# A change to a kernel

A Trainium2 kernel in Tile for eight cores. Each change is traced through the code before it is run; then its result is given, and at the end why.

## The inputs

From the reference program:

~~~python
D_MODEL = 1024
BATCH = 1
SEQ = 256
DEPTH = 2
GRID_W = 64
Q_BLOCK = 128
HEAD_DIM = 64
ROPE_THETA = 10000.0
RMS_EPS = 1e-6
LN_EPS = 1e-5
A_HEADS = 4
A_KV_HEADS = 2
B_HEADS = 4
NA_WIN_H = 8
NA_WIN_W = 16
C_HEADS = 4
C_NOPE = 64
C_ROPE = 32
C_V = 64
C_Q_RANK = 192
C_KV_RANK = 128
D_CH = 256
CONV_W = 31
N_BRANCH = 4
MIX_W = 256
D_FF = 2816
N_EXPERTS = 8
TOP_K = 2
D_FF_EXPERT = 3584
ALPHA = (2 * DEPTH) ** 0.25
BETA = (8 * DEPTH) ** -0.25
D_IN = ((A_HEADS + 2 * A_KV_HEADS) * HEAD_DIM + 3 * B_HEADS * HEAD_DIM
        + C_Q_RANK + C_KV_RANK + C_ROPE + 2 * D_CH + N_BRANCH * D_MODEL)
kernel_name = 'hybrid_gated_encoder_block'
~~~

The reference program's inputs, by name, type and shape, before any split over the cores:

~~~text
x: bfloat16 [1, 256, 1024]
ln_in_g: bfloat16 [1024]
ln_in_b: bfloat16 [1024]
w_in: bfloat16 [2, 1024, 6240]
a_q_norm: bfloat16 [2, 64]
a_k_norm: bfloat16 [2, 64]
b_rpb: bfloat16 [2, 4, 15, 31]
c_q_norm: bfloat16 [2, 192]
c_kv_norm: bfloat16 [2, 128]
c_w_uq: bfloat16 [2, 192, 384]
c_w_ukv: bfloat16 [2, 128, 512]
d_conv_w: bfloat16 [2, 31, 1, 256]
d_conv_b: bfloat16 [2, 256]
d_ln_g: bfloat16 [2, 256]
d_ln_b: bfloat16 [2, 256]
w_branch: bfloat16 [2, 4, 256, 1024]
w_out: bfloat16 [2, 1024, 1024]
ln_mix_g: bfloat16 [2, 1024]
ln_mix_b: bfloat16 [2, 1024]
ffn_w1: bfloat16 [1, 1024, 2816]
ffn_w3: bfloat16 [1, 1024, 2816]
ffn_w2: bfloat16 [1, 2816, 1024]
moe_router: bfloat16 [1, 1024, 8]
moe_w1: bfloat16 [1, 8, 1024, 3584]
moe_w3: bfloat16 [1, 8, 1024, 3584]
moe_w2: bfloat16 [1, 8, 3584, 1024]
ln_ffn_g: bfloat16 [2, 1024]
ln_ffn_b: bfloat16 [2, 1024]
~~~

## The kernel

This version passes the check below. Parts that the changes do not touch are left out, as marked.

~~~python
import contextlib
import numpy as np
import ml_dtypes
from concourse import mybir, bass
AF = mybir.ActivationFunctionType
OP = mybir.AluOpType
AX = mybir.AxisListType
BF = mybir.dt.bfloat16
F32 = mybir.dt.float32
HF = mybir.dt.float16
U32 = mybir.dt.uint32
GROUPS = [list(range(8))]
AXES = ("core_a", "core_b", "hbm")
ALPHA = 4.0 ** 0.25
NCH = 11
def input_shard_spec():
    return {
        "w_branch": (None, None, None, AXES),
        "w_out": (None, AXES, None),
        "ffn_w1": (None, None, AXES),
        "ffn_w3": (None, None, AXES),
        "ffn_w2": (None, AXES, None),
        "moe_w1": (None, AXES, None, None),
        "moe_w3": (None, AXES, None, None),
        "moe_w2": (None, AXES, None, None),
    }
def _consts():
# ... lines 28 to 39 left out
    st = np.clip(p % 64 - 8, 0, 48)
# ... lines 41 to 44 left out
    iota = np.tile(p[None, :] + 1, (128, 1))
    c["cb"] = np.concatenate([np.eye(128), d64, d32, e, j8, mneg], 1).astype(bf)
    c["cb2"] = np.concatenate([tri, iota], 1).astype(bf)
    def rope(rot):
        t = np.arange(256)
        nf = rot // 4
        inv = (10000.0 ** (-np.arange(nf, dtype=np.float32) / nf)).astype(np.float32)
        ang = np.concatenate([(t // 64)[:, None] * inv, (t % 64)[:, None] * inv], -1).astype(np.float32)
        cs, sn = np.cos(ang).T, np.sin(ang).T
        d = np.arange(rot)
        cosd = cs[d // 2]
        sind = sn[d // 2] * np.where(d % 2 == 0, -1.0, 1.0)[:, None]
        return cosd, sind
    ca, sa = rope(64)
    cc, sc = rope(32)
    eps = np.tile(np.array([128e-6, 128e-6, 192e-6, 128e-6], np.float32) / 256.0, (128, 1))
# ... lines 61 to 70 left out
    c["eid"] = np.tile(np.arange(8, dtype=np.float32)[:, None], (1, 128))
    return c
def kernel(tc, ins, outs):
    nc = tc.nc
    V, A, G, T, SY = nc.vector, nc.scalar, nc.gpsimd, nc.tensor, nc.sync
    E = mybir.EngineType
# ... lines 77 to 80 left out
    K = {k: nc.inline_tensor(v, name="c_" + k) for k, v in _consts().items()}
    with contextlib.ExitStack() as es:
        def pool(name, bufs, fn=tc.sbuf_pool):
            return es.enter_context(fn(name=name, bufs=bufs))
# ... lines 85 to 88 left out
        sb = pool("sb", 1)
# ... lines 90 to 94 left out
        def P(dtype=F32, n=512, name="ps"):
            return psp.tile([128, n], dtype, tag="ps", name=name)
        def mm(out, l, r, st=True, sp=True):
            return T.matmul(out, l, r, start=st, stop=sp)
        anchor = [None]
        def load(out, in_):
            i = SY.dma_start(out=out, in_=in_)
            if anchor[0] is not None:
                tc.add_manual_dep(i.ins, anchor[0].ins.name,
                                  mybir.DependencyInfo(mybir.DependencyClass.Sync, mybir.DependencyReason.DATA))
                anchor[0] = None
            return i
        queue = []
        def put(cost, *fs):
            queue.append((cost, fs))
        def issue(budget, after=None):
            if after is not None and queue and queue[0][0] <= budget:
                anchor[0] = after
            while queue and queue[0][0] <= budget:
                cost, fs = queue.pop(0)
                budget -= cost
                for f in fs:
                    f()
        wsrc = cst.tile([128, 256], BF, name="wsrc")
        V.memset(wsrc[:], 1.0)
        wzero = cst.tile([128, 128], BF, name="wzero")
        V.memset(wzero[:], 0.0)
        wdst = pwp.tile([128, 512], F32, name="wdst")
        def warm(n):
            for _ in range(n):
                mm(wdst[:, 0:256], wsrc[:, 0:128], wsrc[:])
        A.preload_act_table_set("natural_log_exp_and_others")
        L = [dict(), dict()]
        def q_mix_crit(l):
            d = L[l]
            src = ins["w_in"][l].rearrange("(k p) f -> p k f", p=128)
            def alloc():
                d["Wm"] = wp.tile([128, 8, 1024], BF, tag="wm", name="wm")
            def ld(dst, n, off):
                return lambda: load(d["Wm"][:, :, dst:dst + n], src[:, :, bass.ds(off, n)])
            def first():
                alloc()
                ld(256, 64, 1632 + h * 64)()
# ... lines 138 to 141 left out
        def swap_cols(l):
            Wm = L[l]["Wm"]
            for dst, srcc, n in ((800, 768, 32), (64, 0, 64), (192, 128, 64)):
                o = Wm[:, :, dst:dst + n].rearrange("p k (i two) -> p k i two", two=2)
                i = Wm[:, :, srcc:srcc + n].rearrange("p k (i two) -> p k i two", two=2)
                for a in range(2):
                    if l == 0:
                        A.activation(o[:, :, :, a], i[:, :, :, 1 - a], AF.Copy)
                    else:
                        V.tensor_copy(o[:, :, :, a], i[:, :, :, 1 - a])
        def q_mix_rest(l):
            d = L[l]
            src = ins["w_in"][l].rearrange("(k p) f -> p k f", p=128)
            def g(n):
                def f():
                    if n == 0:
                        d["Wg"] = wp.tile([128, 8, 4, 128], BF, tag="wg", name="wg")
                    load(d["Wg"][:, :, n, :], src[:, :, bass.ds(2144 + n * 1024 + pid * 128, 128)])
                return f
            def b(n):
                def f():
                    if n == 0:
                        d["wb"] = wp.tile([128, 2, 4, 128], BF, tag="wb", name="wb")
                    load(d["wb"][(n % 2) * 64:(n % 2) * 64 + 64, n // 2, :, :],
                         ins["w_branch"][l, n].rearrange("(h p) f -> p h f", p=64))
                return f
            def o():
                d["wo"] = wp.tile([128, 1024], BF, tag="wo", name="wo")
                load(d["wo"][:], ins["w_out"][l])
            return [g(0), g(2), g(1), g(3), b(0), b(1), b(2), b(3), o]
        def q_small(l):
            d = L[l]
            uq = cst.tile([128, 2, 128], BF, name=f"uq{l}")
            ukv = cst.tile([128, 128], BF, name=f"ukv{l}")
            gq = cst.tile([128, 3], BF, name=f"gq{l}")
            dv = cst.tile([64, 3], BF, name=f"dv{l}")
            wcv = cst.tile([31, 64], BF, name=f"wcv{l}")
            tb = cst.tile([128, 4, 64], BF, name=f"tb{l}")
            d.update(uq=uq, ukv=ukv, gq=gq, dv=dv, wcv=wcv, tb=tb)
            s = ins["c_w_uq"][l]
            cw = ins["d_conv_w"][l, :, 0, :]
            rp = ins["b_rpb"][l]
            lst = [
                lambda: load(wcv[:], cw[:, bass.ds(h * 64, 64)]),
                lambda: load(uq[:, 0, 0:96], s[64:192, bass.ds(h * 96, 96)]),
                lambda: load(uq[64:128, 1, 0:96], s[0:64, bass.ds(h * 96, 96)]),
                lambda: load(ukv[:], ins["c_w_ukv"][l][:, bass.ds(h * 128, 128)]),
                lambda: load(gq[:, 0:1], ins["c_q_norm"][l, 64:192].unsqueeze(1)),
                lambda: load(gq[64:128, 1:2], ins["c_q_norm"][l, 0:64].unsqueeze(1)),
                lambda: load(gq[:, 2:3], ins["c_kv_norm"][l].unsqueeze(1)),
            ]
            for i, nm in enumerate(("d_conv_b", "d_ln_g", "d_ln_b")):
                lst.append(lambda i=i, nm=nm: load(dv[:, i:i + 1], ins[nm][l][bass.ds(h * 64, 64)].unsqueeze(1)))
            for r in range(2):
                base = rp.offset + (h * 15 + 7 - qb * 2 - r) * 31 - 48
                lst.append(lambda r=r, base=base: load(tb[r * 64:r * 64 + 64, :, :],
                                                       bass.AP(rp.tensor, base, [[1, 64], [31, 4], [1, 64]])))
            return lst
        xt = chp.tile([128, 2, 1024], BF, tag="ch", name="xt")
# ... lines 201 to 203 left out
        identf = cst.tile([128, 128], F32, name="identf")
        cb = cst.tile([128, 640], BF, name="cb")
        load(identf[:], K["identf"][:])
        lin = cst.tile([16, 128], BF, name="lin")
# ... lines 208 to 210 left out
        cf = cst.tile([128, 516], F32, name="cf")
        csq = cst.tile([128, 128], F32, name="csq")
        ga = cst.tile([64, 4], BF, name="ga")
        selpar = cst.tile([8, 64], F32, name="selpar")
        crit = q_mix_crit(0)
        small = q_small(0)
        lnv = cst.tile([48, 128], BF, name="lnv")
# ... lines 218 to 234 left out
        ident = cst.tile([128, 128], HF, name="ident")
# ... lines 236 to 238 left out
        fw1 = fwp.tile([128, 8, 352], BF, tag="fw1", name="fw1")
        fw3 = fwp.tile([128, 8, 352], BF, tag="fw3", name="fw3")
        fw2 = fwp.tile([128, 3, 1024], BF, tag="fw2", name="fw2")
        put(1.46, *r0[4:8])
        put(0.8, r0[8])
        def ldf(w, nm, hf):
            return lambda: load(w[:, 4 * hf:4 * hf + 4, :], ins[nm][0, hf * 512:hf * 512 + 512].rearrange("(k p) f -> p k f", p=128))
# ... lines 246 to 266 left out
        rt = cst.tile([128, 8, 8], BF, name="rt")
        eid = cst.tile([128, 1], F32, name="eid")
        fgb = cst.tile([128, 2, 256], BF, name="fgb")
        cb2 = cst.tile([128, 256], BF, name="cb2")
        blk = cst.tile([128, 128], F32, name="blk")
        def ldm():
            load(rt[:], ins["moe_router"][0].rearrange("(k p) e -> p k e", p=128))
            load(eid[:], K["eid"][bass.ds(pid, 1)].rearrange("o p -> p o"))
            load(cb2[:], K["cb2"][:])
            for i, nm in enumerate(("ln_ffn_g", "ln_ffn_b")):
                load(fgb[:, i, :], bass.AP(ins[nm][1].tensor, ins[nm][1].offset, [[0, 32], [256, 4], [1, 256]]))
            load(blk[:], nc.inline_tensor(_blk(), name="c_blk")[:])
# ... lines 279 to 282 left out
        NG = 14
        def slots():
            for _ in range(NCH):
                yield chp.tile([128, 2048], BF, tag="ch", name="c")[:]
            w = wp.tile([128, 4, 2048], BF, tag="wm", name="wm")
            for i in range(4):
                yield w[:, i, :]
            w = wp.tile([128, 2, 2048], BF, tag="wg", name="wg")
            for i in range(2):
                yield w[:, i, :]
            for nm, sz in (("fw1", 2816), ("fw3", 2816), ("fw2", 3072)):
                yield fwp.tile([128, sz], BF, tag=nm, name=nm)[:, 0:2048]
            w = wp.tile([128, 4, 2048], BF, tag="wm", name="wm")
            for i in range(4):
                yield w[:, i, :]
            w = wp.tile([128, 2, 2048], BF, tag="wg", name="wg")
            for i in range(2):
                yield w[:, i, :]
            while True:
                yield chp.tile([128, 2048], BF, tag="ch", name="c")[:]
        sl = slots()
        wch = [[None] * 3 for _ in range(NG)]
        def ldc(g, j, hf):
            def f():
                if hf == 0:
                    wch[g][j] = next(sl).rearrange("p (k f) -> p k f", k=8 if j < 2 else 2)
                t = wch[g][j]
                if j == 2:
                    load(t[:, hf:hf + 1, :], m2[:, g * 2 + hf:g * 2 + hf + 1, :])
                else:
                    load(t[:, hf * 4:hf * 4 + 4, :], (m1, m3)[j][:, hf * 4:hf * 4 + 4, g * 256:g * 256 + 256])
            return f
# ... lines 315 to 318 left out
        def cconst(name, v, shape=(128, 1), dt=F32):
            t = cst.tile(list(shape), dt, name=name)
            V.memset(t[:], v)
            return t
        e5 = cconst("e5", 1e-5)
        e1 = cconst("e1", 1.0)
        e0 = cconst("e0", 0.0)
        ones = cconst("ones", 1.0, (128, 128), BF)
        onesk = cconst("onesk", 1.0 / 1024.0, (128, 128), BF)
        def small_consts():
            V.tensor_copy(ident[:], identb)
            pg = P()
            mm(pg[:, 0:4], esw, ga[:])
            g2 = cst.tile([128, 4], F32, name="g2")
            V.tensor_copy(g2[:], pg[:, 0:4])
            d32f = cst.tile([128, 64], F32, name="d32f")
            V.tensor_copy(d32f[:], d32)
            return g2, d32f
        def prep_taps(l):
            d = L[l]
            wcf = cst.tile([128, 16], F32, name=f"wcf{l}")
# ... lines 340 to 345 left out
            diag = cst.tile([128, 16, 64], BF, name="diag", tag="diag")
# ... lines 347 to 349 left out
        def prep_rope(l):
            cs = cst.tile([128, 384], F32, name="csg", tag="csg")
            V.tensor_scalar(out=cs[:, 0:256], in0=csa, scalar1=g2[:, l:l + 1], scalar2=8.0 * 2.0 ** 0.5 / 16.0, op0=OP.mult, op1=OP.mult)
            V.tensor_scalar(out=cs[:, 256:384], in0=csa[:, bass.ds(qb * 128, 128)], scalar1=g2[:, 2 + l:3 + l], scalar2=2.0 ** 0.5 / 16.0, op0=OP.mult, op1=OP.mult)
            L[l]["cs"] = cs
        def prep_small(l):
            d = L[l]
            V = G if l == 0 else nc.vector
            gqf = cst.tile([128, 3], F32, name=f"gqf{l}")
# ... lines 359 to 362 left out
            CD = F32 if l == 0 else HF
            WD = F32 if l == 0 else BF
            uqg = cst.tile([128, 2, 128], WD, name=f"uqg{l}")
# ... lines 366 to 374 left out
            if l == 0:
                ukvg = cst.tile([128, 128], F32, name=f"ukvg{l}")
                V.tensor_copy(ukvg[:], ukv[:])
            dvf = cst.tile([64, 3], F32, name=f"dvf{l}")
# ... lines 379 to 381 left out
        def rsqrt(out, in_, eps):
            A.activation(out, in_, AF.Ln, bias=eps)
            A.activation(out, out, AF.Exp, scale=-0.5)
        def sigmoid(out, in_):
            A.activation(out, in_, AF.Exp, scale=-1.0)
            A.activation(out, out, AF.Ln, bias=e1[0:out.shape[0]])
            A.activation(out, out, AF.Exp, scale=-1.0)
        def gather(out_ap, in_ap, pattern):
            with tc.collective(replica_groups=GROUPS, shared_outs=[out_ap], sems=1) as cc:
                (recv,) = cc.sems
                inc = cc.remote_dma_broadcast_einops(out_ap, in_ap, remote_sem=recv, repeat=pattern)
                cc.wait_inc(recv, inc, acquire=[out_ap])
        def all_to_all(in_ap, pattern, tag="big"):
            rx = s2.tile([128, 8, 256], HF, tag=tag, name="rx")
            with tc.collective(replica_groups=GROUPS, shared_outs=[rx[:]], sems=1) as cc:
                (recv,) = cc.sems
                inc = cc.remote_dma_broadcast_einops(rx[:], in_ap, remote_sem=recv, rearrange=pattern)
                cc.wait_inc(recv, inc, acquire=[rx[:]])
            return rx
        def add_slots(rx):
            pz = [P() for _ in range(2)]
            for i in range(2):
                for r in range(8):
                    mm(pz[i][:, 0:128], ident[:], rx[:, r, i * 128:i * 128 + 128], r == 0, r == 7)
            return [p_[:, 0:128] for p_ in pz]
        def add_res(z, pz, res):
            for i in range(2):
                V.tensor_tensor(out=z[:, i * 128:i * 128 + 128], in0=pz[i], in1=res[:, i * 128:i * 128 + 128], op=OP.add)
        kB_ = cst.tile([128, 384], HF, name="kB")
        G.memset(kB_[64:128, :], 0.0)
        upad_ = cst.tile([64, 288], HF, name="upad")
        G.memset(upad_[:], 0.0)
        L[0].update(kB=kB_, upad=upad_)
        for l in range(2):
            L[l]["cC"] = cst.tile([128, 512], F32 if l == 0 else HF, name=f"cC{l}")
            G.memset(L[l]["cC"][0:64, 384:512], 0.0)
        st_in = sb.tile([128, 2, 6], F32, name="st_in")
        mv = sb.tile([128, 2, 3], F32, name="mv_in")
        rsn = sb.tile([128, 2], F32, name="rsn_in")
        xns = [chp.tile([128, 1024], F32, tag="ch", name="xn") for _ in range(2)]
        junk = chp.tile([128, 2, 1024], BF, tag="ch", name="junk")
        linf = cst.tile([128, 2, 8], F32, name="linf")
# ... lines 424 to 427 left out
        rsqrt(rsn[:, 0:1], mv[:, 0, 1:2], e5[:])
        V.tensor_scalar(out=junk[:, 1, :], in0=xt[:, 1, :], scalar1=1.0 / 1024.0, scalar2=0.0, op0=OP.mult, op1=OP.add, accum_out=mv[:, 1, 0:1])
        V.scalar_tensor_tensor(out=mv[:, 1, 2:3], in0=mv[:, 1, 0:1], scalar=mv[:, 1, 0:1], in1=mv[:, 1, 1:2], op0=OP.mult, op1=OP.subtract)
        A.activation(rsn[:, 1:2], mv[:, 1, 2:3], AF.Ln, bias=e5[:], scale=-1.0)
        A.activation(rsn[:, 1:2], rsn[:, 1:2], AF.Exp, scale=-0.5)
        warm(20)
        plin = P()
        mm(plin[:, 0:16], lin[:], cb[0:16, 0:16])
# ... lines 436 to 440 left out
        xT = s2.tile([128, 8, 256], HF, name="xT")
        xL = chp.tile([128, 8, 256], HF, tag="ch", name="xL")
        xfs = [chp.tile([128, 4, 256], F32, tag="ch", name="xf") for _ in range(2)]
        pts = [psp.tile([128, 2, 256], F32, tag="ps", name="pt") for _ in range(4)]
        for t in range(2):
            for c in range(8):
                T.transpose(pts[c // 2][:, c % 2, t * 128:t * 128 + 128], xns[t][:, c * 128:c * 128 + 128], identf[:])
        warm(12)
        for q in range(4):
            for k in range(2):
                c = q * 2 + k
                o, i = xfs[c // 4][:, c % 4, :], pts[q][:, k, :]
                if q % 2 == 0:
                    A.activation(o, i, AF.Identity, scale=linf[:, 0, c:c + 1], bias=linf[:, 1, c:c + 1])
                else:
                    V.tensor_scalar(out=o, in0=i, scalar1=linf[:, 0, c:c + 1], scalar2=linf[:, 1, c:c + 1], op0=OP.mult, op1=OP.add)
            if q % 2:
                V.tensor_copy(xT[:, 2 * q - 2:2 * q + 2, :].rearrange("p c t -> p (c t)")[:, 0:512], xfs[q // 2][:, 0:2, :].rearrange("p c t -> p (c t)"))
                A.activation(xT[:, 2 * q:2 * q + 2, :], xfs[q // 2][:, 2:4, :], AF.Copy)
        xo0 = sb.tile([128, 8, 128], HF, name="xo")
# ... lines 461 to 465 left out
        xoL = sb.tile([128, 8, 128], HF, name="xoL")
        V.tensor_copy(xoL[:], xL[:, :, bass.ds(qb * 128, 128)])
        def cut(ap):
            return ap.rearrange("p (r t) -> p r t", t=32)
        lnf = cst.tile([128, 48], HF, name="lnf")
        def prep_ln():
            pl = P()
            mm(pl[:, 0:48], lnv[:], cb[0:48, 0:48])
            V.tensor_copy(lnf[:], pl[:, 0:48])
        def banks(c2):
            return [P() for _ in range(2 if c2 == 3 else 1)]
        def half(pf, i):
            return pf[1][:, 0:256] if i and len(pf) == 2 else pf[0][:, i * 256:i * 256 + 256]
        def evac(fp, pf, c2):
            o = fp[:].rearrange("p s (c t) -> p s c t", t=32)[:, :, c2 * 2:c2 * 2 + 2, :]
            if c2 == 3:
                for i in range(2):
                    src = pf[i][:, 0:256].rearrange("p (s t) -> p s t", t=32)
                    a_ = A.activation(o[:, :, i, :], src, AF.Copy) if i == 0 else V.tensor_copy(o[:, :, i, :], src)
                return a_
            i = pf[0][:].rearrange("p (i s t) -> p s i t", i=2, t=32)
            if c2 % 2 == 0:
                return A.activation(o, i, AF.Copy)
            return V.tensor_copy(o, i)
        def prep_gain(j):
            gb = s2.tile([128, 2, 8, 32], HF, name="gb")
            for i in range(2):
                c0 = (i * 3 + j) * 8
                G.tensor_copy(gb[:, i, :, :], lnf[:, c0:c0 + 8].unsqueeze(2).to_broadcast([128, 8, 32]))
            return gb
        def sum_ln(fp, res, j, gb, aq, during):
            rx = all_to_all(fp[:], "R p S n -> S p R n")
            during()
            pz = add_slots(rx)
            z = sb.tile([128, 256], HF, name="z")
            zsq = sb.tile([128, 256], BF, name="zsq")
            add_res(z, pz, res)
            for i in range(2):
                cs_ = slice(i * 128, i * 128 + 128)
                V.tensor_tensor(out=zsq[:, cs_], in0=z[:, cs_], in1=z[:, cs_], op=OP.mult)
            warm(2)
            pst, psm = P(), P()
            for c in range(8):
                mm(psm[:, 0:32], onesk[:], z[:, c * 32:c * 32 + 32], c == 0, c == 7)
            for c in range(8):
                mm(pst[:, 32:64], onesk[:], zsq[:, c * 32:c * 32 + 32], c == 0, c == 7)
            warm(33 if j != 1 else 11)
            def bc(ap):
                return ap.unsqueeze(1).to_broadcast([128, 8, 32])
            mn = sb.tile([128, 32], HF, name="mn")
            vr = sb.tile([128, 32], F32, name="mv")
# ... lines 517 to 519 left out
            rs = sb.tile([128, 32], HF, name="rs")
            A.activation(vr[:], vr[:], AF.Ln, bias=e5[:])
            A.activation(rs[:], vr[:], AF.Exp, scale=-0.5)
            u = sb.tile([128, 8, 32], HF, name="u")
            z3 = z[:].rearrange("p (c t) -> p c t", t=32)
# ... lines 525 to 527 left out
            xb = sb.tile([128, 8, 32], HF, name="xb")
            a_ = V.tensor_tensor(out=xb[:], in0=u[:], in1=gb[:, 1], op=OP.add)
            if j == 1:
                return xb, a_
            issue(aq, a_)
            xG = s2.tile([128, 8, 256], HF, name="xT")
            gather(xG[:], xb[:].rearrange("p c t -> p (c t)"), "R p f -> S p R f")
            resn = s2.tile([128, 256], F32, name="ax")
            G.tensor_scalar(out=resn[:], in0=xb[:].rearrange("p c t -> p (c t)"), scalar1=ALPHA, scalar2=0.0, op0=OP.mult, op1=OP.add)
            return xG[:].rearrange("p r (c t) -> p r c t", c=8), resn
        def mixer(l, x, res, nq):
# ... lines 539 to 541 left out
            CD = F32 if l == 0 else HF
# ... lines 543 to 545 left out
            else:
                xo = sb.tile([128, 8, 128], HF, name="xo")
# ... lines 548 to 550 left out
            def proj(out, c0, c1, rs, begin=True, end=True):
                first = None
                for i, r in enumerate(rs):
                    for k in range(8):
                        st, sp = begin and i == 0 and k == 0, end and i == len(rs) - 1 and k == 7
                        if len(r.shape) == 4:
                            m_ = mm(cut(out), Wm[:, k, c0:c1], r[:, :, k, :], st, sp)
                        else:
                            m_ = mm(out, Wm[:, k, c0:c1], r[:, k, :], st, sp)
                        first = first or m_
                return first
            proj(pD[:, 0:256], 256, 384, [x])
            sg = sb.tile([64, 256], F32, name="sg")
            sigmoid(sg[:], pD[64:128, 0:256])
            if l == 0:
                prep_taps(0)
# ... lines 567 to 572 left out
            u2 = sb.tile([128, 160], HF, name="u2")
# ... lines 574 to 579 left out
            sq = sb.tile([128, 512], HF, name="sq")
            A.activation(sq[:, 0:256], pC[:, 0:256], AF.Square, scale=1.0 / 16.0)
            A.activation(sq[:, 256:384], pCq[:, 0:128], AF.Square, scale=1.0 / 16.0)
            V.tensor_scalar(out=cC[:, 0:256], in0=pC[:, 0:256], scalar1=gqf[:, 2:3], scalar2=None, op0=OP.mult)
            V.tensor_scalar(out=cC[:, 256:384], in0=pCq[:, 0:128], scalar1=gqf[:, 0:1], scalar2=None, op0=OP.mult)
            pst = P()
            mm(pst[0:64, 0:256], ones[:, 0:64], sq[:, 0:256])
            for t in range(2):
                mm(pst[:, 256 + t:257 + t], sq[:, t * 128:t * 128 + 128], ones[:, 0:1])
            A.activation(sq[64:128, 384:512], pSq[64:128, 0:128], AF.Square, scale=1.0 / 16.0)
            A.activation(kB[0:64, 256:384], pSq[0:64, 0:128], AF.Copy)
            A.activation(kB[0:64, 0:256], pS[64:128, 0:256], AF.Copy)
            V.tensor_scalar(out=cC[64:128, 384:512], in0=pSq[64:128, 0:128], scalar1=gqf[64:128, 1:2], scalar2=None, op0=OP.mult)
            pe = sb.tile([128, 256], CD, name="pe")
# ... lines 594 to 597 left out
            ub = sb.tile([64, 256], HF, name="ub")
            A.activation(ub[:, 0:128], pU[0:64, 0:128], AF.Identity, bias=dvf[:, 0:1])
            A.activation(ub[:, 128:256], pU[0:64, 0:128], AF.Square, bias=dvf[:, 0:1])
            rsk = sb.tile([64, 256], F32, name="rsk")
            rsqrt(rsk[:], pst[0:64, 0:256], epsv[0:64, 0:1])
# ... lines 603 to 607 left out
            ysO = sb.tile([128, 2, 128], HF, name="ysO")
            vv = sb.tile([128, 2, 192], HF, name="vv")
            S = {}
            def score(w):
                S[w] = dict(ps=P())
                o = S[w]["ps"][:, 0:256]
                if w == "b":
                    mm(o, j8, tb[:].rearrange("p a b -> p (a b)"), True, False)
                    mm(o.rearrange("p (a b) -> p a b", a=4), identb, mneg, False, False)
                    mm(o, kB[:, 256:384], kB[:, 0:256], False, True)
                    S[w].update(scale=0.125, vcol=64, dst=ysO[64:128, 0, :])
                elif w == "a":
                    mm(o, PA[:, 256:384], kA[:])
                    S[w].update(scale=rst[:, 3:4], vcol=0, dst=ysO[0:64, 0, :])
                else:
                    mm(o, qC[:], kC[:])
                    S[w].update(scale=rst[:, 2:3], vcol=128, dst=ysO[0:64, 1, :])
            def soft1m(w):
                d_ = S[w]
                m = sb.tile([128, 4], F32, name="m" + w)
                V.reduce_max(m[:, 0:1], d_["ps"][:, 0:256], axis=AX.X)
                V.tensor_scalar(out=m[:, 1:2], in0=m[:, 0:1], scalar1=d_["scale"], scalar2=-1.0, op0=OP.mult, op1=OP.mult)
                d_.update(m=m)
            def soft1e(w):
                d_ = S[w]
                m = d_["m"]
                p = sb.tile([128, 256], HF, name="p" + w)
                A.activation(p[:], d_["ps"][:, 0:256], AF.Exp, scale=d_["scale"], bias=m[:, 1:2], accum_out=m[:, 2:3])
                d_.update(p=p)
            def soft2(w):
                m, p = S[w]["m"], S[w]["p"]
                V.reciprocal(m[:, 3:4], m[:, 2:3])
                V.tensor_scalar(out=p[:], in0=p[:], scalar1=m[:, 3:4], scalar2=None, op0=OP.mult)
            def trans(w):
                ptp = psp.tile([128, 2, 128], HF, tag="ps", name="ptp")
                for t in range(2):
                    T.transpose(ptp[:, t, :], S[w]["p"][:, t * 128:t * 128 + 128], ident[:])
                pT = sb.tile([128, 2, 128], HF, name="pT" + w)
                V.tensor_copy(pT[:], ptp[:])
                S[w]["pT"] = pT
            def pv(w):
                py = P()
                dst, vcol = S[w]["dst"], S[w]["vcol"]
                b0 = dst.start_partition()
                for t in range(2):
                    mm(py[b0:b0 + 64, 0:128], vv[:, t, vcol:vcol + 64], S[w]["pT"][:, t, :], t == 0, t == 1)
                A.activation(dst, py[b0:b0 + 64, 0:128], AF.Copy)
            Wg = d["Wg"]
            tg = [sb.tile([128, 512], F32, name=f"tg{j}") for j in range(2)]
            pgs = {}
            def gate_mm(j, i, k0=0, k1=8):
                if i == 0 and k0 == 0:
                    pgs[j] = P()
                for k in range(k0, k1):
                    mm(cut(pgs[j][:, i * 256:i * 256 + 256]), Wg[:, k, 2 * i + j, :], x[:, :, k, :], k == 0, k == 7)
            PA = sb.tile([128, 384], HF, name="PA")
            sqA = sb.tile([128, 384], HF, name="sqA")
            V.tensor_tensor(out=PA[:, 0:256], in0=pA[:, 0:256], in1=cs[:, 0:256], op=OP.mult)
            pUs = P()
            mm(pUs[0:1, 0:256], ones[0:64, 0:1], ub[:])
            us = sb.tile([1, 256], F32, name="us")
            a_ = A.activation(us[:], pUs[0:1, 0:256], AF.Copy)
            issue(nq[1], a_)
            usG = sb.tile([8, 256], F32, name="usG")
            gather(usG[:], us[:], "R p f -> S (R p) f")
            A.activation(sqA[:, 0:256], pA[:, 0:256], AF.Square, scale=1.0 / 16.0)
            score("b")
            pK = P()
# ... lines 676 to 680 left out
            rst = sb.tile([128, 4], F32, name="rst")
            V.tensor_tensor(out=rst[:, 0:2], in0=pst[:, 256:258], in1=epsv[:, 0:2], op=OP.add)
            V.tensor_tensor(out=rst[:, 2:3], in0=psq[:, 0:1], in1=epsv[:, 2:3], op=OP.add)
            kC = sb.tile([128, 256], CD, name="kC")
            A.activation(kC[64:128], pK[64:128, 0:256], AF.Copy)
# ... lines 686 to 688 left out
            qC = sb.tile([128, 128], CD, name="qC")
# ... lines 690 to 697 left out
            rsa = sb.tile([128, 256], F32, name="rsa")
            rsqrt(rsa[:], pKs[:, 0:256], epsv[:, 3:4])
            A.activation(sqA[:, 256:384], pQA[:, 0:128], AF.Square, scale=1.0 / 16.0)
            score("c")
            soft1m("c")
            soft1e("b")
            kA = sb.tile([128, 256], HF, name="kA")
# ... lines 705 to 707 left out
            um = sb.tile([64, 4, 128], F32, name="um")
            soft1e("c")
            mm(psq[:, 1:2], sqA[:, 256:384], ones[:, 0:1])
            V.tensor_tensor(out=rst[:, 3:4], in0=psq[:, 1:2], in1=epsv[:, 3:4], op=OP.add)
            rsqrt(rst[:, 3:4], rst[:, 3:4], e0[:])
            pV = P()
            pvt = pV[:].rearrange("p (t c) -> p t c", t=2)
            pVT = P() if l == 1 else None
            def values(i):
                if l == 0:
                    for k in range(8):
                        mm(pvt[:, i, 0:128], xT[:, k, i * 128:i * 128 + 128], Wm[:, k, 896:1024], k == 0, k == 7)
                else:
                    for k in range(i * 4, i * 4 + 4):
                        mm(cut(pVT[:, 0:256]), Wm[:, k, 896:1024], x[:, :, k, :], k == 0, k == 7)
            values(0)
            score("a")
# ... lines 725 to 738 left out
            V.tensor_tensor(out=um[:, 2, :], in0=um[:, 2, :], in1=um[:, 1, :], op=OP.mult)
            V.tensor_scalar(out=um[:, 3, :], in0=um[:, 2, :], scalar1=dvf[:, 1:2], scalar2=dvf[:, 2:3], op0=OP.mult, op1=OP.add)
            for t in range(2):
                V.tensor_scalar(out=vv[:, t, 128:192], in0=pV[:, t * 256 + 128:t * 256 + 192], scalar1=rst[:, t:t + 1], scalar2=None, op0=OP.mult)
            if l == 1:
                vT = sb.tile([128, 256], HF, name="vT")
                A.activation(vT[:], pVT[:, 0:256], AF.Copy)
                pvt = psp.tile([128, 2, 128], HF, tag="ps", name="pvt")
                for t in range(2):
                    T.transpose(pvt[:, t, :], vT[:, t * 128:t * 128 + 128], ident[:])
            A.activation(vv[:, :, 0:128], pvt[:, :, 0:128], AF.Copy)
            sigmoid(um[:, 0, :], um[:, 3, :])
            trans("c")
            soft2("a")
            gate_mm(0, 1, 4, 8)
            pv("b")
            pv("c")
            trans("a")
            gate_mm(1, 0, 0, 2)
            pv("a")
            a_ = V.tensor_tensor(out=ysO[64:128, 1, :], in0=um[:, 0, :], in1=um[:, 3, :], op=OP.mult)
            issue(nq[2], a_)
            ysG = s2.tile([128, 8, 2, 128], HF, tag="big", name="ysG")
            gather(ysG[:].rearrange("p r j t -> p r (j t)"), ysO[:].rearrange("p j t -> p (j t)"), "R p f -> S p R f")
            wb, wo = d["wb"], d["wo"]
            sigmoid(tg[0][:], pgs[0][:])
            gate_mm(1, 0, 2, 8)
            gate_mm(1, 1)
            warm(2)
            sigmoid(tg[1][:], pgs[1][:])
            if l == 0:
                prep_ln()
                res = s2.tile([128, 256], F32, name="ax")
                V.tensor_tensor(out=res[:].rearrange("p (c t) -> p c t", t=32), in0=xT[:, :, bass.ds(pid * 32, 32)],
                                in1=xL[:, :, bass.ds(pid * 32, 32)], op=OP.add)
                V.tensor_scalar(out=res[:], in0=res[:], scalar1=ALPHA, scalar2=None, op0=OP.mult)
            gb = prep_gain(l)
            mj = []
            for j in range(2):
                pb = P()
                for i in range(2):
                    for hh in range(4):
                        a_ = mm(pb[:, i * 256:i * 256 + 256], wb[j * 64:j * 64 + 64, i, hh, :],
                                ysG[j * 64:j * 64 + 64, 2 * hh:2 * hh + 2, i, :], hh == 0, hh == 3)
                m_ = sb.tile([128, 512], HF, name=f"mj{j}")
                V.tensor_tensor(out=m_[:], in0=tg[j][:], in1=pb[:], op=OP.mult)
                mj.append(m_)
            V.tensor_tensor(out=mj[0][:], in0=mj[0][:], in1=mj[1][:], op=OP.add)
            mg = sb.tile([128, 256], HF, name="mg")
            V.tensor_tensor(out=mg[:], in0=mj[0][:, 0:256], in1=mj[0][:, 256:512], op=OP.add)
            fp = s2.tile([128, 8, 256], HF, tag="big", name="fp")
            warm(10)
            for c2 in range(4):
                pf = banks(c2)
                for i in range(2):
                    c = c2 * 2 + i
                    mm(half(pf, i), wo[:, c * 128:c * 128 + 128], mg[:])
                a_ = evac(fp, pf, c2)
            issue(nq[3], a_)
            return sum_ln(fp, res, l, gb, nq[4], lambda: warm(22))
        def ffn(x, res, nq):
            gb = prep_gain(2)
            hh = sb.tile([128, 3, 256], HF, name="hh")
            for f in range(3):
                w = 128 if f < 2 else 96
                ph = P()
                for i, W in enumerate((fw1, fw3)):
                    for k in range(8):
                        mm(cut(ph[0:w, i * 256:i * 256 + 256]), W[:, k, f * 128:f * 128 + w], x[:, :, k, :], k == 0, k == 7)
                th = s2.tile([128, 256], F32, name="th")
                sigmoid(th[0:w], ph[0:w, 0:256])
                V.tensor_tensor(out=th[0:w], in0=th[0:w], in1=ph[0:w, 0:256], op=OP.mult)
                V.tensor_tensor(out=hh[0:w, f, :], in0=th[0:w], in1=ph[0:w, 256:512], op=OP.mult)
            fp = s2.tile([128, 8, 256], HF, tag="big", name="fp")
            for c2 in range(4):
                pf = banks(c2)
                for i in range(2):
                    c = c2 * 2 + i
                    for f in range(3):
                        w = 128 if f < 2 else 96
                        mm(half(pf, i), fw2[0:w, f, c * 128:c * 128 + 128], hh[0:w, f, :], f == 0, f == 2)
                a_ = evac(fp, pf, c2)
            issue(nq[0], a_)
            def during():
                warm(14)
                prep_taps(1)
                warm(6)
                swap_cols(1)
            out = sum_ln(fp, res, 2, gb, nq[1], during)
            prep_rope(1)
            prep_small(1)
            return out
        x = xT[:].rearrange("p c (r t) -> p r c t", t=32)
        issue(2.3)
        x, res = mixer(0, x, None, (0, 9.3, 6.1, 5.1, 13.0))
        x, res = ffn(x, res, (5.1, 8.0))
        xb, xdone = mixer(1, x, res, (0, 8.0, 5.7, 5.1, 8))
        phs = [P(name=f"ph{i}") for i in range(2)]
        def zeroed():
            py = [P(name=f"py{i}") for i in range(2)]
            for p_ in py:
                mm(p_[:], wzero[:], wsrc[:, 0:1].to_broadcast([128, 512]), True, False)
            return py
        plg = P()
        for c in range(8):
            mm(plg[0:32, 0:8], xb[:, c, :], rt[:, c, :], c == 0, c == 7)
        lgo = sb.tile([32, 8], F32, name="lgo")
        V.tensor_copy(lgo[:], plg[0:32, 0:8])
        ptk = [psp.tile([128, 512], HF, tag="ps", name="ptk") for _ in range(2)]
        for c in range(8):
            T.transpose(ptk[c // 4][0:32, c % 4 * 128:c % 4 * 128 + 128], xb[:, c, :], ident[:])
        tok = sb.tile([32, 1024], HF, name="tok")
        A.activation(tok[:, 0:512], ptk[0][0:32, :], AF.Copy)
        a_ = V.tensor_copy(tok[:, 512:1024], ptk[1][0:32, :])
        for p_ in phs:
            A.activation(p_[:], wsrc[:, 0:1].to_broadcast([128, 512]), AF.Copy, scale=0.0)
        warm(5)
        py = zeroed()
        issue(8, a_)
        lg = sb.tile([128, 2, 8], F32, name="lg")
        xk = s2.tile([128, 2, 1024], HF, tag="big", name="xk")
# ... lines 860 to 864 left out
        top = sb.tile([128, 2, 8], F32, name="top")
        tix = sb.tile([128, 2, 8], U32, name="tix")
# ... lines 867 to 870 left out
        msk = sb.tile([128, 2, 2], HF, name="msk")
        V.tensor_scalar(out=msk[:], in0=tix[:, :, 0:2], scalar1=eid[:, 0:1], scalar2=None, op0=OP.is_equal)
        sel = sb.tile([128, 2], F32, name="sel")
        V.tensor_tensor(out=sel[:], in0=msk[:, :, 0], in1=msk[:, :, 1], op=OP.add)
        tri, iota = cb2[:, 0:128], cb2[:, 128:256]
        pps = P()
        def count(j, terms):
            for i, (w, t) in enumerate(terms):
                for c in range(2):
                    mm(pps[:, j:j + 1], w, msk[:, t, c:c + 1], i + c == 0, i + c == len(terms))
        count(0, [(tri, 0)])
        count(1, [(ones[:], 0), (tri, 1)])
        count(2, [(ones[:], 0), (ones[:], 1)])
        warm(3)
        pos = sb.tile([128, 2], F32, name="pos")
        def onehot(pos):
            Ph = sb.tile([128, 2, 128], HF, name="Ph", tag="Ph")
            for t in range(2):
                V.tensor_scalar(out=Ph[:, t, :], in0=iota, scalar1=pos[:, t:t + 1], scalar2=sel[:, t:t + 1],
                                op0=OP.is_equal, op1=OP.mult)
            return Ph
        V.tensor_copy(pos[:], pps[:, 0:2])
        Ph = onehot(pos)
        cnt = sb.tile([1, 2], mybir.dt.int32, name="cnt")
        V.tensor_copy(cnt[:, 0:1], pps[0:1, 2:3])
        V.tensor_scalar(out=cnt[:, 1:2], in0=pps[0:1, 2:3], scalar1=1.0, scalar2=128.0, op0=OP.max, op1=OP.min)
        def routed(Ph):
            xe = sb.tile([128, 8, 128], BF, name="xe", tag="xe")
            for q, (k0, k1) in enumerate(((0, 4), (4, 6), (6, 8))):
                pe_ = P()
                for k in range(k0, k1):
                    for t in range(2):
                        mm(pe_[:, (k - k0) * 128:(k - k0) * 128 + 128], xk[:, t, k * 128:k * 128 + 128], Ph[:, t, :], t == 0, t == 1)
                o = xe[:, k0:k1, :].rearrange("p a b -> p (a b)")
                i = pe_[:, 0:(k1 - k0) * 128]
                if q == 1:
                    V.tensor_copy(o, i)
# ... lines 908 to 910 left out
        def token_gates():
            w2 = sb.tile([128, 2, 2], F32, name="w2")
            dlt = sb.tile([128, 2], F32, name="dlt")
            V.tensor_tensor(out=dlt[:], in0=top[:, :, 1], in1=top[:, :, 0], op=OP.subtract)
            A.activation(w2[:, :, 1], dlt[:], AF.Exp)
            V.tensor_scalar(out=dlt[:], in0=w2[:, :, 1], scalar1=1.0, scalar2=None, op0=OP.add)
            V.reciprocal(w2[:, :, 0], dlt[:])
            V.tensor_tensor(out=w2[:, :, 1], in0=w2[:, :, 1], in1=w2[:, :, 0], op=OP.mult)
            V.tensor_tensor(out=w2[:], in0=w2[:], in1=msk[:], op=OP.mult)
            gate = sb.tile([128, 2], F32, name="gate")
            V.tensor_tensor(out=gate[:], in0=w2[:, :, 0], in1=w2[:, :, 1], op=OP.add)
            return gate
        def as_f32(Ph):
            Pf = sb.tile([128, 2, 128], F32, name="Pf", tag="Pf")
            V.tensor_copy(Pf[:], Ph[:])
            return Pf
        def slot_gates(Ph, Pf):
            pt_ = psp.tile([128, 2, 128], HF, tag="ps", name="pt_")
            PT = sb.tile([128, 2, 128], HF, name="PT", tag="PT")
            for t in range(2):
                T.transpose(pt_[:, t, :], Ph[:, t, :], ident[:])
            V.tensor_copy(PT[:], pt_[:])
            pg_ = P()
            for t in range(2):
                mm(pg_[:, 0:1], Pf[:, t, :], gate[:, t:t + 1], t == 0, t == 1)
            gs = sb.tile([128, 1], F32, name="gs", tag="gs")
            V.tensor_copy(gs[:], pg_[:, 0:1])
            return PT, gs
# ... lines 939 to 943 left out
        def expert(xe, weights, dyn, py, between=None):
            def sized(ap):
                return ap.shape_from_register(shape) if dyn else ap
            def down(ht, c, g):
                order = [(f2, q) for f2 in range(2) for q in range(2)]
                if g == NG - 1:
                    order.sort(key=lambda o: o[1])
                for f2, q in order:
                    for k in range(4):
                        kd = q * 4 + k
                        mm(sized(py[q][:, k * 128:k * 128 + 128]), c[:, f2, kd * 128:kd * 128 + 128], sized(ht[:, f2 * 128:f2 * 128 + 128]),
                           False, g == NG - 1 and f2 == 1 and k == 3)
            wait = []
            for g in range(NG):
                a, b, c = weights(g)
                ph = phs[g % 2]
                for i, W in enumerate((a, b)):
                    for f2 in range(2):
                        for k in range(8):
                            mm(sized(ph[:, i * 256 + f2 * 128:i * 256 + f2 * 128 + 128]), W[:, k, f2 * 128:f2 * 128 + 128],
                               sized(xe[:, k, :]), k == 0, k == 7)
                if g == 1 and between is not None:
                    between()
                if wait and g not in (NG - 3, NG - 2):
                    down(*wait.pop(0))
                th = s2.tile([128, 256], F32, name="th")
                sigmoid(th[:], ph[:, 0:256])
                V.tensor_tensor(out=th[:], in0=th[:], in1=ph[:, 0:256], op=OP.mult)
                ht = s3.tile([128, 256], BF, name="ht")
                V.tensor_tensor(out=ht[:], in0=th[:], in1=ph[:, 256:512], op=OP.mult)
                wait.append((ht, c, g))
            for w_ in wait:
                down(*w_)
            return py
        def scatter(py, PT, gs, yo, add):
            yt = sb.tile([128, 8, 128], HF, name="yt", tag="tg0")
            ye = sb.tile([128, 1024], HF, name="ye", tag="ye")
# ... lines 981 to 986 left out
            for q in range(2):
                pt_ = psp.tile([128, 512], HF, tag="ps", name="pt_")
# ... lines 989 to 991 left out
                if q == 0:
                    A.activation(o, pt_[:], AF.Copy, scale=gs[:, 0:1])
                else:
                    V.tensor_scalar(out=o, in0=pt_[:], scalar1=gs[:, 0:1], scalar2=None, op0=OP.mult)
            for dh in range(2):
                for t in range(2):
                    pz = P()
                    o = yo[:, t, dh * 512:dh * 512 + 512]
                    if dh and t and not add:
                        pz2 = P()
                        for i, p_ in enumerate((pz, pz2)):
                            c0 = i * 256
                            mm(p_[:, 0:256], PT[:, t, :], ye[:, dh * 512 + c0:dh * 512 + c0 + 256])
# ... lines 1005 to 1008 left out
                        continue
                    mm(pz[:], PT[:, t, :], ye[:, dh * 512:dh * 512 + 512])
                    if add:
                        V.tensor_tensor(out=o, in0=o, in1=pz[:], op=OP.add)
                    elif t == 0:
                        A.activation(o, pz[:], AF.Copy)
                    else:
                        V.tensor_copy(o, pz[:])
        def streamed(g):
            while queue and len(queue) > (NG - 1 - g) * 6:
                issue(0.8)
            if g > 0:
                issue(4.8)
            return wch[g]
        def reload(g):
            t = []
            for j in range(3):
                w = chp.tile([128, 2048], BF, tag="ch", name="c")[:].rearrange("p (k f) -> p k f", k=8 if j < 2 else 2)
                SY.dma_start(out=w, in_=m2[:, g * 2:g * 2 + 2, :] if j == 2 else (m1, m3)[j][:, :, g * 256:g * 256 + 256])
                t.append(w)
            return t
        gate = token_gates()
        Pf = as_f32(Ph)
        res = sb.tile([128, 256], HF, name="res")
        A.dma_start(out=res[:], in_=tok[:].rearrange("p (q f) -> p q f", q=4))
        ncnt = nc.values_load(cnt[0:1, 0:1], min_val=0, max_val=256,
                              skip_runtime_bounds_check_because="a count of the 256 tokens")
        side = {}
        def between():
            side["PT"], side["gs"] = slot_gates(Ph, Pf)
            V.tensor_scalar(out=res[:], in0=res[:], scalar1=ALPHA, scalar2=None, op0=OP.mult)
        expert(xe, streamed, True, py, between)
        PT, gs = side["PT"], side["gs"]
        yo = s2.tile([128, 2, 1024], HF, tag="big", name="yo")
        scatter(py, PT, gs, yo, False)
        with tc.If(ncnt > 128):
            V.tensor_scalar(out=pos[:], in0=pos[:], scalar1=-128.0, scalar2=None, op0=OP.add)
            Ph2 = onehot(pos)
            PT2, gs2 = slot_gates(Ph2, as_f32(Ph2))
            scatter(expert(routed(Ph2), reload, False, zeroed()), PT2, gs2, yo, True)
        rx = all_to_all(yo[:].rearrange("p t (q f) -> p (t q) f", q=4), "R (S a) b f -> S (a b) R f", tag="xT")
        zr = sb.tile([128, 256], HF, name="zr", tag="z")
        acc = sb.tile([128, 4, 128], HF, name="acc", tag="tg1")
        pz = P()
        for r in range(8):
            mm(pz[:, 0:128], ident[:], rx[:, r, 128:256], r == 0, r == 7)
        V.tensor_tensor(out=acc[:], in0=rx[:, 0:4, 0:128], in1=rx[:, 4:8, 0:128], op=OP.add)
        V.tensor_tensor(out=acc[:, 0:2, :], in0=acc[:, 0:2, :], in1=acc[:, 2:4, :], op=OP.add)
        V.tensor_tensor(out=acc[:, 2, :], in0=acc[:, 0, :], in1=acc[:, 1, :], op=OP.add)
        V.tensor_tensor(out=zr[:, 128:256], in0=pz[:, 0:128], in1=res[:, 128:256], op=OP.add)
        V.tensor_tensor(out=zr[:, 0:128], in0=acc[:, 2, :], in1=res[:, 0:128], op=OP.add)
        zr = zr[:]
        st = sb.tile([128, 2], F32, name="fst")
        junk = sb.tile([128, 256], BF, name="zb")
        A.activation(junk[:], zr, AF.Square, accum_out=st[:, 1:2])
        V.reduce_sum(st[:, 0:1], zr, axis=AX.X)
        pfs = P()
        mm(pfs[:, 0:2], blk[:], st[:])
        ms = sb.tile([128, 3], F32, name="ms")
        V.tensor_copy(ms[:, 0:1], pfs[:, 0:1])
        V.scalar_tensor_tensor(out=ms[:, 1:2], in0=ms[:, 0:1], scalar=ms[:, 0:1], in1=pfs[:, 1:2], op0=OP.mult, op1=OP.subtract)
        A.activation(ms[:, 2:3], ms[:, 1:2], AF.Ln, bias=e5[:], scale=-1.0)
        A.activation(ms[:, 2:3], ms[:, 2:3], AF.Exp, scale=-0.5)
        fo = sb.tile([128, 256], F32, name="xa")
        V.scalar_tensor_tensor(out=fo[:], in0=zr, scalar=ms[:, 0:1], in1=fgb[:, 0, :], op0=OP.subtract, op1=OP.mult)
        fob = sb.tile([128, 256], BF, name="zsq")
        V.scalar_tensor_tensor(out=fob[:], in0=fo[:], scalar=ms[:, 2:3], in1=fgb[:, 1, :], op0=OP.mult, op1=OP.add)
        oG = s2.tile([128, 8, 256], BF, tag="big", name="oG")
        dst = outs[0][0].rearrange("t d -> (t d)").rearrange("(r p f) -> p r f", r=8, p=128)
# ... lines 1078 to 1085 left out
def _blk():
    p = np.arange(128)
    return ((p[:, None] // 4 == p[None] // 4) / 1024.0).astype(np.float32)
~~~

## The check

Each version is built for the chip and then run in the instruction-level simulator with its race detector on. The run must end, and the outputs must be finite and agree with the reference within bounds. A version can fail by a data race, a semaphore race, a deadlock, NaN or inf, wrong values, a read of memory that it has not written, or a refusal by the build. The simulator fills memory that was never written with NaN and refuses most reads of bytes that still belong to an earlier tile. Tile gives a tile its slot at its first write; tiles of one tag take their slots in the order in which the code first writes them, while other ready work may be reordered; a deadlock over slots is found when the kernel is built. The race detector takes semaphore waits and drains, with what follows from them, as order. Queue order serves between TensorE's matmuls and transposes, except in the row-tile case below; on another engine it does not order a compute instruction's write after an earlier compute instruction's read, whatever the distance. It also counts as data races, when nothing orders them, two engines on one PSUM bank and 32-partition quadrant, reads included; two matmuls from different row tiles of one tiling mode into one bank and quadrant; and two Pool instructions in which different Q7 cores both read or both write the same 16 partitions, the cores being counted from each operand's start partition. A wait on an engine's compute instruction covers its earlier compute instructions. Most reads of SBUF or PSUM bytes last written under another tensor's name are refused, padding included.

## Change 1, to the kernel above

~~~diff
--- before.py
+++ after.py
@@ -168,7 +168,7 @@
             def o():
                 d["wo"] = wp.tile([128, 1024], BF, tag="wo", name="wo")
                 load(d["wo"][:], ins["w_out"][l])
-            return [g(0), g(2), g(1), g(3), b(0), b(1), b(2), b(3), o]
+            return [g(0), g(1), g(2), g(3), b(0), b(1), b(2), b(3), o]
         def q_small(l):
             d = L[l]
             uq = cst.tile([128, 2, 128], BF, name=f"uq{l}")
@@ -659,7 +659,7 @@
                 if i == 0 and k0 == 0:
                     pgs[j] = P()
                 for k in range(k0, k1):
-                    mm(cut(pgs[j][:, i * 256:i * 256 + 256]), Wg[:, k, 2 * i + j, :], x[:, :, k, :], k == 0, k == 7)
+                    mm(cut(pgs[j][:, i * 256:i * 256 + 256]), Wg[:, k, 2 * j + i, :], x[:, :, k, :], k == 0, k == 7)
             PA = sb.tile([128, 384], HF, name="PA")
             sqA = sb.tile([128, 384], HF, name="sqA")
             V.tensor_tensor(out=PA[:, 0:256], in0=pA[:, 0:256], in1=cs[:, 0:256], op=OP.mult)
@@ -774,14 +774,14 @@
                 V.tensor_scalar(out=res[:], in0=res[:], scalar1=ALPHA, scalar2=None, op0=OP.mult)
             gb = prep_gain(l)
             mj = []
-            for j in range(2):
+            for i in range(2):
                 pb = P()
-                for i in range(2):
+                for j in range(2):
                     for hh in range(4):
-                        a_ = mm(pb[:, i * 256:i * 256 + 256], wb[j * 64:j * 64 + 64, i, hh, :],
-                                ysG[j * 64:j * 64 + 64, 2 * hh:2 * hh + 2, i, :], hh == 0, hh == 3)
-                m_ = sb.tile([128, 512], HF, name=f"mj{j}")
-                V.tensor_tensor(out=m_[:], in0=tg[j][:], in1=pb[:], op=OP.mult)
+                        mm(pb[:, j * 256:j * 256 + 256], wb[j * 64:j * 64 + 64, i, hh, :],
+                           ysG[j * 64:j * 64 + 64, 2 * hh:2 * hh + 2, i, :], hh == 0, hh == 3)
+                m_ = sb.tile([128, 512], HF, name=f"mj{i}")
+                V.tensor_tensor(out=m_[:], in0=tg[i][:], in1=pb[:], op=OP.mult)
                 mj.append(m_)
             V.tensor_tensor(out=mj[0][:], in0=mj[0][:], in1=mj[1][:], op=OP.add)
             mg = sb.tile([128, 256], HF, name="mg")
~~~

### Trace

1. The diff, hunk by hunk.
 - Hunk 1: `q_mix_rest` returns its gate loads as g(0), g(1), g(2), g(3) instead of g(0), g(2), g(1), g(3). It touches tile `Wg` (tag "wg") and the DMA order.
 - Hunk 2: `gate_mm` takes `Wg[:, k, 2 * j + i, :]` instead of `2 * i + j`. It touches which gate lands in which half of `pgs[j]`.
 - Hunk 3: the branch loop puts `i` outside and `j` inside. `pb` (tag "ps", one 2 KiB bank) is now allocated per `i`, its halves are chosen by `j`, `m_` is named by `i` and multiplied by `tg[i]`, and the assignment to `a_` goes.

2. Hunk 1, allocation. Does the tile still exist before each load? `if n == 0: d["Wg"] = wp.tile(...)` runs in g(0), which is still first, so g(1) to g(3) find it. Each closure writes its own slice `d["Wg"][:, :, n, :]` from column `2144 + n * 1024 + pid * 128`. Gate n still lies at index n, whatever the order. All four loads have one size, and the list keeps nine entries, so `put(1.46, *r0[4:8])` and `put(0.8, r0[8])` still take b(0) to b(3) and o. The first write of tag "wg" stays g(0).

3. Hunk 2, gate indices. The printed calls are `gate_mm(0, 1, 4, 8)`, `gate_mm(1, 0, 0, 2)`, `gate_mm(1, 0, 2, 8)` and `gate_mm(1, 1)`; the earlier ones for j = 0 fall in left-out lines. By the new index, (0,0) reads gate 0, (0,1) gate 1, (1,0) gate 2 and (1,1) gate 3. A (j, i) region is accumulated by calls that share (j, i), so one region never mixes two gates. After `sigmoid(tg[j][:], pgs[j][:])`, `tg[0]` holds gates 0 and 1 in columns 0:256 and 256:512, and `tg[1]` holds gates 2 and 3.

4. Hunk 3, values. Does each branch meet its own gate? `b(n)` loads branch n into `wb[(n % 2) * 64 : ... + 64, n // 2]`, so `wb[j * 64:..., i]` is branch 2i+j. `ysG[j*64:..., ..., i, :]` is the matching output: `ysO[0:64, 0]` is "a", `ysO[64:128, 0]` is "b", `ysO[0:64, 1]` is "c" and `ysO[64:128, 1]` is the conv branch.
 - Trip i=0: `pb[:, 0:256]` is branch 0 and `pb[:, 256:512]` branch 1, times `tg[0]` = gates 0, 1.
 - Trip i=1: branches 2 and 3, times `tg[1]` = gates 2, 3.
 The pairing is right. The sum of `mj[0]` and `mj[1]`, then of the two halves in `mg`, covers all four branches once. Values would be unaltered apart from rounding order.

5. Hunk 3, names and shapes. `m_` keeps shape [128, 512] and the names mj0 and mj1. Each slice of `pb` is 256 fp32 columns, 1 KiB, so the pair fills exactly one bank. The tag "ps" is still allocated twice in the loop. The dropped `a_` is assigned again by `a_ = evac(fp, pf, c2)` before `issue(nq[3], a_)` reads it, so no stale anchor results.

6. Hunk 3, accumulation bits. Does the start flag of the j=1 group spoil the j=0 group? The Trainium skill's PSUM page says that `first_mm` clears the bits of the whole bank on the written quadrants, but not the data. Group j=0 ends with hh=3 before j=1 begins at hh=0, so if the writes landed one after another, the finished sums in columns 0:256 would stay. Under that premise this closes; whether the premise holds is a separate question.

7. Hunk 3, row tiles. Which rows of the array do the matmuls use? For j=0 the stationary operand is `wb[0:64, i, hh, :]` and the moving one `ysG[0:64, ...]`: K = 64, starting at partition 0. For j=1 both start at partition 64, again K = 64. The TensorE page says that the row position comes from where `lhsT` and `rhs` start in SBUF. So j=0 runs on row tile 0 and j=1 on row tile 64, in one tiling mode (64 rows, 128 columns).

8. Where do they write? In trip i=0, `pb[:, 0:256]` and `pb[:, 256:512]` are two column ranges of one bank, and M = 128 output partitions reach all four quadrants in both cases. The issue order is j=0 hh=0..3, then j=1 hh=0..3: the fourth matmul (rows 0:64) and the fifth (rows 64:128) target the same bank and quadrants. Disjoint columns do not separate them, because the conflict is counted by bank and 32-partition quadrant.

9. Does anything order the fourth and fifth? Both are TensorE instructions, and no instruction of another engine stands between them that the fifth would have to await. The fifth reads `wb` and `ysG`, already awaited, and writes fresh columns. Queue order serves between TensorE instructions except across row tiles of one tiling mode in one bank and quadrant, which is exactly this case. The skill's PSUM page states that different row tiles may not access one bank at once and that software must synchronise them; it measured error 1004 for such writes at 4 or more fp32 columns, and here each has 256.

10. What did the old loop do? With `j` outside, each `pb = P()` received only matmuls of one row tile: j=0 in the first bank, j=1 in a second. Two live PSUM tiles never share a bank, as both are still unread when written back to back. The swap removes that separation.

11. Remaining trip. Trip i=1 takes another `pb` and repeats the same pattern of row tiles 0 and 64 in one bank. The mixer runs for l=0 and l=1, so the pattern occurs four times per core. The read `V.tensor_tensor(out=m_[:], in0=tg[i][:], in1=pb[:], ...)` depends on all eight matmuls and so is ordered after them; it adds no conflict.

12. Weighing. The reindexing of gates and branches is consistent (steps 2 to 5) and the flags would hold under serial writes (step 6). The fault met first is in layer 0's branch loop: matmuls from row tiles 0 and 64 write one PSUM bank and quadrant with nothing between them. It stands on every schedule, since the conflicting group sits in one bank by construction. The forecast is a data race of the PSUM bank kind.

Verdict before the run: it fails with a data race (chance of passing: 4 in 100).

### Result

The version failed with a data race.

~~~text
concourse.bass_interp.WorkerRaceCondition: Worker process crashed during simulation: 1 (exit code 1), 2 (exit code 1), 3 (exit code 1), 4 (exit code 1), 5 (exit code 1), 7 (exit code 1), 8 (exit code 1)
Worker 1 raised bass_rust.PsumBankConflict: PSUM bank conflict (core 0): PE WRITE(ps_739) and the earlier PE WRITE(ps_739) both use PSUM bank 3, partitions 0-31, and nothing orders them: the earlier instruction is PE instruction #464 and engine PE is only synchronized with PE instructions through #422. PSUM collision: two Tensor Engine matmuls from different row tiles (stationary operands at SBUF partitions 0 and 64, tiling mode 64x128) write the same PSUM bank quadrant (partitions 0-127 and 0-127) without ordering. The PE array runs different row tiles of one tiling mode concurrently; on trn2 [cut]
Prior Instruction I-743 :  PE Matmult out=[dt.float32@ps_739_set:[[512, 128], [1, 256]]] in=[dt.float16@ysG_703_set+1536:[[2048, 64], [256, 2], [1, 128]], dt.bfloat16@wb_332_set+384:[[1024, 64], [1, 128]]] start_tensor_calc=False stop_tensor_calc=True tile_size=(64, 128) tile_position=(0, 0) ldweights=False  layer=timed_kernel
Current Instruction I-744 :  PE Matmult out=[dt.float32@ps_739_set+256:[[512, 128], [1, 256]]] in=[dt.float16@ysG_703_set+131072:[[2048, 64], [256, 2], [1, 128]], dt.bfloat16@wb_332_set+65536:[[1024, 64], [1, 128]]] start_tensor_calc=True stop_tensor_calc=False tile_size=(64, 128) tile_position=(64, 0) ldweights=False  layer=timed_kernel
Prior Instruction Traceback:
File "kernel.py", line 833, in kernel
x, res = mixer(0, x, None, (0, 9.3, 6.1, 5.1, 13.0))
File "kernel.py", line 781, in mixer
mm(pb[:, j * 256:j * 256 + 256], wb[j * 64:j * 64 + 64, i, hh, :],
File "kernel.py", line 98, in mm
return T.matmul(out, l, r, start=st, stop=sp)
~~~

## Trying a fix

Steps 7 to 9 found it. I-743 is trip i=0, j=0, hh=3 (tile position (0, 0), offset 0); I-744 is j=1, hh=0 ((64, 0), offset 256); both write ps_739, bank 3. Each row tile needs its own `pb`, with `i` kept outside.

~~~diff
--- before.py
+++ after.py
@@ -776,11 +776,11 @@
             mj = []
             for i in range(2):
-                pb = P()
+                m_ = sb.tile([128, 512], HF, name=f"mj{i}")
                 for j in range(2):
+                    pb = P()
                     for hh in range(4):
-                        mm(pb[:, j * 256:j * 256 + 256], wb[j * 64:j * 64 + 64, i, hh, :],
+                        mm(pb[:, 0:256], wb[j * 64:j * 64 + 64, i, hh, :],
                            ysG[j * 64:j * 64 + 64, 2 * hh:2 * hh + 2, i, :], hh == 0, hh == 3)
-                m_ = sb.tile([128, 512], HF, name=f"mj{i}")
-                V.tensor_tensor(out=m_[:], in0=tg[i][:], in1=pb[:], op=OP.mult)
+                    V.tensor_tensor(out=m_[:, j * 256:j * 256 + 256], in0=tg[i][:, j * 256:j * 256 + 256], in1=pb[:, 0:256], op=OP.mult)
                 mj.append(m_)
             V.tensor_tensor(out=mj[0][:], in0=mj[0][:], in1=mj[1][:], op=OP.add)
~~~

Every `pb` now takes matmuls of one row tile, and a reused slot waits for the multiply that read it, which itself waited for those matmuls. The loop allocates four "ps" tiles instead of two; each is released by its own multiply, so no deadlock over slots is expected. The two multiplies fill disjoint halves of `m_`, leaving gate pairing intact. The remaining risk is a fault in the left-out gate calls, which seems small. Chance of passing: 94 in 100.

The patched version passed the check.

The run confirms that separate banks for the two row tiles close the race in both layers and that the values stay within bounds; the patched version was not run on a chip. The patch cures the fault, with `i` still outside. It gives up the single full bank per pair: four "ps" tiles and four 256-column multiplies replace two of each. One `pb` per `j`, allocated before the `i` loop, would also separate the row tiles.

## Why change 1 failed

The rule that decides the case is on the Trainium skill's PSUM page: different row tiles of one tiling mode may not write one bank and quadrant at the same time, and software must order them. By the check, TensorE queue order does not serve across row tiles of one tiling mode in one bank and quadrant. Before the change, each `pb` held the matmuls of one row tile only, and two live PSUM tiles never share a bank.

A run on a chip would be harmed: the page records collision errors measured at 4 or more fp32 columns, and each write here has 256.

The trace in hindsight. The forecast was right, by the right cause. Steps 7 to 9 decided it.

Step 10 gives a reason that the code does not secure: "as both are still unread when written back to back". The old loop issued `V.tensor_tensor(... in1=pb[:] ...)` inside each trip, and no order keeps the first bank unread until the second is written. Its protection is that each bank held one row tile; a bank reused later waits for the multiply that read it.

Step 11's "four times per core" recounts correctly: two trips in two layers. Only the first trip in the first layer is shown failing; the patched version changed all four and passed. Step 6's open premise is settled: serial writes are not ensured. Step 2's order of gate loads and step 3's renumbering ran in the patched version and passed along with it.

Step 9 calls `wb` "already awaited" at the fifth matmul, which the first four do not show: they read `wb[0:64, 0]`, loaded by `b(0)`, while the fifth is the first in the loop to read `wb[64:128, 0]`, loaded by `b(1)`. The conclusion stands, because a wait for that load does not order the fifth matmul after the fourth.

To carry over. When a loop swap regroups matmuls into PSUM tiles, list the SBUF start partition of each operand with K below 128; outputs from different row tiles of one tiling mode must not fall in one bank and 32-partition quadrant, even at disjoint columns, unless a wait or an explicit drain orders them.
